# A change to a kernel

A Trainium2 kernel in raw Bass. Each change is traced through the code before it is run; then its result is given, and at the end why.

## The inputs

From the reference program:

~~~python
D_MODEL = 1024
BATCH = 1
SEQ = 512
DEPTH = 2
N_MIXERS = 2
N_MLA_LAYERS = (DEPTH + N_MIXERS - 1) // N_MIXERS
N_RNN_LAYERS = DEPTH // N_MIXERS
N_HEADS = 16
Q_LORA = 384
KV_LORA = 256
QK_NOPE = 64
QK_ROPE = 32
QK_HEAD = QK_NOPE + QK_ROPE
V_HEAD = 64
ROPE_THETA = 10000.0
Q_BLOCK = 128
D_RNN = D_MODEL
RNN_BLOCKS = 4
RNN_BW = D_RNN // RNN_BLOCKS
CONV_W = 4
LRU_C = 8.0
N_EXPERTS = 32
N_GROUPS = 8
EXPERTS_PER_GROUP = N_EXPERTS // N_GROUPS
TOP_K = 2
D_EXPERT = 512
MOE_BLOCK = 128
EPS = 1e-6
kernel_name = "hybrid_mla_rglru_grouped_moe_adaln"
~~~

The reference program's inputs, by name, type and shape:

~~~text
x: float32 [1, 512, 1024]
c: float32 [1, 1024]
positions: int32 [1, 512]
norm_mix: float32 [2, 1024]
norm_ffn: float32 [2, 1024]
w_ada: float32 [2, 1024, 6144]
b_ada: float32 [2, 6144]
mla_w_in: float32 [1, 1024, 672]
mla_q_a_norm: float32 [1, 384]
mla_kv_a_norm: float32 [1, 256]
mla_w_q_b: float32 [1, 384, 1536]
mla_w_kv_b: float32 [1, 256, 2048]
mla_q_norm: float32 [1, 96]
mla_k_norm: float32 [1, 96]
mla_w_o: float32 [1, 1024, 1024]
rnn_w_in: float32 [1, 1024, 2048]
rnn_conv_w: float32 [1, 4, 1024]
rnn_conv_b: float32 [1, 1024]
rnn_lam_f: float32 [1, 1024]
rnn_w_rf: float32 [1, 4, 256, 256]
rnn_b_rf: float32 [1, 1024]
rnn_w_if: float32 [1, 4, 256, 256]
rnn_b_if: float32 [1, 1024]
rnn_lam_b: float32 [1, 1024]
rnn_w_rb: float32 [1, 4, 256, 256]
rnn_b_rb: float32 [1, 1024]
rnn_w_ib: float32 [1, 4, 256, 256]
rnn_b_ib: float32 [1, 1024]
rnn_w_o: float32 [1, 1024, 1024]
w_router: float32 [1024, 32]
router_bias: float32 [32]
moe_w_gu: float32 [2, 32, 1024, 1024]
moe_w_dn: float32 [2, 32, 512, 1024]
~~~

## The kernel

This version passes the check below. Parts that the changes do not touch are left out, as marked.

~~~python
from contextlib import ExitStack
import numpy as np
import concourse.bass as bass
from concourse import mybir
P = 128
F32 = mybir.dt.float32
I32 = mybir.dt.int32
ALU = mybir.AluOpType
ACT = mybir.ActivationFunctionType
AX = mybir.AxisListType
D = 1024
SEQ = 512
KT = D // P
TT = SEQ // P
HALF = 512
H = 16
QL, KVL, ROPE, NOPE, VH = 384, 256, 32, 64, 64
# ... lines 18 to 20 left out
NE, NG, EPG = 32, 8, 4
FE = 512
FT = FE // P
# ... lines 24 to 34 left out
MAX_EXTRA = 28
GROUP = 4
SKIP = 1 << 20
ROWS = 32
TILES = P // ROWS
QD = D // TILES
QF = FE // TILES
# ... lines 42 to 44 left out
CAP = [2, 2, 2, 2, 5, 4, 3, 3, 3] + [2] * (HEAVY - TRIPLE) + [1] * (NE - HEAVY)
FAR_STEP = 8
OVCOL = 85
NCOL = OVCOL + MAX_EXTRA
def column(o, j):
    return o + NE * min(j, 2) + FAR_STEP * max(j - 2, 0)
RUN = ([0, 1, 2, 3, 20, 9, 21, 8, 22, 10, 23, 7, 24, 11, 25, 5, 26, 12, 27, 4, 6]
       + list(range(13, HEAVY)) + [28, 29, 30, 31])
BLOCKS = [(o, j) for o in RUN for j in range(CAP[o])]
NB = len(BLOCKS)
NU = NB // TILES
assert sorted(RUN) == list(range(NE)) and NB == NU * TILES == sum(CAP)
assert max(column(o, j) for o, j in BLOCKS) < OVCOL
assert len({column(o, j) for o, j in BLOCKS}) == NB
ORDER = []
for _o, _j in BLOCKS:
    if _o not in ORDER:
        ORDER.append(_o)
PLACE = {_o: _n for _n, _o in enumerate(ORDER)}
# ... lines 64 to 76 stand in the diff
for _name, _rows in (("norm_mix", 16), ("conv_w", 32), ("conv_b", 8), ("lam_f", 8), ("b_rf", 8),
                     ("b_if", 8), ("lam_b", 8), ("b_rb", 8), ("b_ib", 8)):
# ... lines 79 to 82 left out
STAGES = {}
# ... lines 84 to 86 left out
    STAGES[name] = len(OWNER)
# ... lines 88 to 144 left out
    return who, sum(1 for o in OWNER[:g + 1] if o == who)
def trunk(nc, x, c, positions, norm_mix, norm_ffn, w_ada, b_ada, mla_w_in, mla_q_a_norm, mla_kv_a_norm,
# ... lines 147 to 150 left out
    with ctx:
        def sb(name, shape, dt=F32):
            return ctx.enter_context(nc.sbuf_tensor(name, shape, dt))
        def sem(name):
            return ctx.enter_context(nc.semaphore(name))
        ps = ctx.enter_context(nc.psum_tensor("ps", [P, 8, HALF], F32))
# ... lines 157 to 159 left out
        ring_gu1 = sb("ring_gu1", [P, KT * D])
        ring_gu = (ring_gu0, ring_gu1)
        ring_dn = (ring_dn0, ring_dn1)
        arena = sb("arena", [P, 18944])
        x_tok = sb("x_tok", [P, TT, D])
        gate_bc = sb("gate_bc", [P, 2, D])
        ident = sb("ident", [P, P])
        ones = sb("ones", [P, P])
        before = sb("before", [P, P])
# ... lines 169 to 187 left out
        pos_i = sb("pos_i", [P, TT], I32)
# ... lines 189 to 191 left out
        up_e = sb("up_e", [P, TT, NE])
# ... lines 193 to 217 stand in the diff
                n *= d
            v = t[:, off:off + n]
            if len(dims) == 2:
                v = v.rearrange("p (a b) -> p a b", a=dims[0])
            elif len(dims) == 3:
                v = v.rearrange("p (a b c) -> p a b c", a=dims[0], b=dims[1])
            assert len(dims) < 4
            return v
# ... lines 226 to 245 left out
        mla_small = sb("mla_small", [P, 576])
# ... lines 247 to 259 left out
        mla_big = sb("mla_big", [P, 2 * TT * H + 2 * TT * ROPE])
# ... lines 261 to 303 left out
        ahead = view(arena, 15360, NE, NE)
# ... lines 305 to 311 left out
        slot_i = mla_small[:, 2 * NCOL:3 * NCOL].bitcast(I32)
# ... lines 313 to 315 left out
        acc1_first, acc1_next, acc1_last = view(ring_gu0, 0, 3 * D), view(ring_gu0, 6144, 2 * D), view(arena, 11264, D)
# ... lines 317 to 355 stand in the diff
        def chunk(u, k):
            return slice(k, D, KT) if u else slice(k * P, (k + 1) * P)
        def counts(value):
            return not (isinstance(value, int) and value <= 0)
        def emptied(g):
            who, n = evacuated(g)
            return S["a_free" if who == "A" else "d_free"], n
# ... lines 363 to 366 left out
        def picked_bank(l, t, hf):
            return STAGES[f"picks{l}_{t + hf}"] if t else STAGES[f"picks{l}_0"] + hf
        def in_order(eng, name):
            n = [0]
            def then(ins):
                n[0] += 1
                ins.then_inc(S[name], 1)
                eng.wait_ge(S[name], n[0])
            return then
        def at(i):
            return slice(i, i + 1) if isinstance(i, int) else bass.ds(i, 1)
# ... lines 378 to 384 stand in the diff
        GU = [view(ring_gu1, 0, KT, D), view(ring_gu0, 0, KT, D), view(arena, 0, KT, D)]
        DN = [view(ring_dn0, 0, FT, D), view(ring_dn1, 0, FT, D), view(arena, 8192, FT, D)]
        gu_halves = [arena[:, 0:KT * HALF], arena[:, KT * HALF:KT * D]]
# ... lines 388 to 391 left out
        def ada_buf(n):
            slot = ada_slot(n)
            return view((ring_gu0, ring_gu1)[slot // 2], (slot % 2) * 4096, 4, D)
        def landed(place, l):
            return (place // RING + 1 + IN_SLOT[place % RING] * l) * 16
        def gu_landed(place, l):
# ... lines 398 to 403 stand in the diff
            return moe_w_gu[l, e].rearrange("(p k) n -> p (k n)", k=KT)
# ... lines 405 to 407 left out
        def _(sp):
# ... lines 409 to 442 left out
            for l in range(2):
                if l == 0:
                    sp.wait_ge(S["ada_used"], 12)
                    for r in range(2 * KT):
# ... lines 447 to 463 left out
                        if KT + FT <= r:
                            part = slice((r - KT - FT) * D, (r - KT - FT + 1) * D)
                            sp.dma_start(gu_halves[0][:, part], gu_rows(l, 2)[:, part]).then_inc(S["gu_in2"], 16)
                    sp.wait_ge(S["unit"], STAGES["proj0_7"] + 1)
                    sp.dma_start(GU[0].rearrange("p k n -> p (k n)"), gu_rows(l, 0)).then_inc(S["gu_in0"], 16)
                    sp.wait_ge(S["unit"], STAGES["cond1"] + 3)
                    sp.dma_start(GU[1].rearrange("p k n -> p (k n)"), gu_rows(l, 1)).then_inc(S["gu_in1"], 16)
                    sp.dma_start(DN[1].rearrange("p k n -> p (k n)"), dn_rows(l, 1)).then_inc(S["dn_in1"], 16)
                    sp.wait_ge(S["cond_saved"], 16 * TILES)
# ... lines 473 to 479 stand in the diff
                        load_xb(b)
# ... lines 481 to 485 left out
                    sp.dma_start(GU[1].rearrange("p k n -> p (k n)"), gu_rows(l, 1)).then_inc(S["gu_in1"], 16)
                    sp.dma_start(DN[0].rearrange("p k n -> p (k n)"), dn_rows(l, 0)).then_inc(S["dn_in0"], 16)
                    sp.dma_start(DN[2].rearrange("p k n -> p (k n)"), dn_rows(l, 2)).then_inc(S["dn_in2"], 16)
# ... lines 489 to 509 left out
                sp.wait_ge(S["gu_done"], gone(MORE_PLACE, l))
                sp.wait_ge(S["dn_done"], gone(MORE_PLACE, l))
                with sp.Fori(0, MAX_EXTRA // GROUP) as group:
                    with sp.If(n_more > group * GROUP):
                        with sp.Fori(group * GROUP, group * GROUP + GROUP) as u:
                            e = sp.value_load(more_i[0:1, bass.ds(u, 1)], min_val=0, max_val=NE - 1)
                            sp.wait_ge(o["dn_done"], u + 1)
                            sp.dma_start(GU[0].rearrange("p k n -> p (k n)"), gu_rows(l, e)).then_inc(o["w_in"], 16)
                            sp.dma_start(DN[0].rearrange("p k n -> p (k n)"), dn_rows(l, e)).then_inc(o["w_in"], 16)
# ... lines 519 to 528 stand in the diff
                    load_xb(0)
                    load_gt(0)
                    load_rg(0)
            for i in range(TT):
                sp.wait_ge(S["resid_ready"], 3 * TT + i + 1)
                sp.dma_start(out_rows[i], x_tok[:, i, :]).then_inc(S["out_done"], 16)
            sp.wait_ge(S["out_done"], 16 * TT)
        @block.gpsimd
        def _(pool):
# ... lines 538 to 546 left out
            def iota(t, pattern, base, cm):
                then(g.iota(t, pattern=pattern, base=base, channel_multiplier=cm,
                            allow_small_or_imprecise_dtypes=True))
            iota(down_e[:, :, :], [[0, TT], [-1, NE]], NE, 0)
            iota(up_e[:, :, :], [[0, TT], [1, NE]], 0, 0)
# ... lines 552 to 564 stand in the diff
            pool.wait_ge(S["ada_used"], 12)
            g.memset(acc1_first, 0.0).then_inc(S["acc1_zero"], 1)
            pool.wait_ge(S["acc1_zero"], 1)
            g.dma_start(acc1_first[0:1, :], b_ada[1:2, 0:3 * D]).then_inc(S["acc1_bias"], 16)
# ... lines 569 to 591 left out
            for l in range(2):
                if l == 1:
                    for b in range(NBLK):
# ... lines 595 to 601 left out
                        pool.sem_inc(S["gelu_ready"], 1)
                for i in range(TT):
# ... lines 604 to 669 stand in the diff
            pe.wait_ge(S["pool_const"], 1)
# ... lines 671 to 673 left out
            tr(bank(g)[:, 0:NVROW], vrows[:, :], ident[0:NVROW, 0:NVROW]).then_inc(S["unit"], 1)
            tr(bank(g + 1)[:, 0:48], brows[:, :], ident[0:48, 0:48]).then_inc(S["unit"], 1)
            tr(bank(g + 2)[:, 0:7], mrows[:, :], ident[0:7, 0:7]).then_inc(S["unit"], 1)
# ... lines 677 to 731 left out
                    tile_logits(l, TT - 2).then_inc(S["unit"], 1)
                    tile_transposed(l, TT - 1)
                    fold_logits(l, 0, range(TT - 1))
                    tile_logits(l, TT - 1).then_inc(S["unit"], 1)
# ... lines 736 to 917 left out
            for l in range(2):
# ... lines 919 to 1015 left out
                if l == 0:
                    for last_unit in last_of("cond1", 3):
# ... lines 1018 to 1028 stand in the diff
                    for k in ks:
                        pair = w[:, k, :].rearrange("p (two s f) -> p two s f", two=2, s=TILES)
                        for s_ in range(TILES):
                            last = mm(ps[s_ * ROWS:(s_ + 1) * ROWS, pb, 0:2 * QF].rearrange("p (a b) -> p a b", a=2),
                                      rows[:, k, :], pair[:, :, s_, :], start=(k == 0), stop=(k == KT - 1))
                    return last
                def down(pb, src, w):
                    for f in range(FT):
                        for s_ in range(TILES):
                            last = mm(ps[s_ * ROWS:(s_ + 1) * ROWS, pb, 0:QD], src[:, f * ROWS:(f + 1) * ROWS],
                                      w[:, f, s_ * QD:(s_ + 1) * QD], start=(f == 0), stop=(f == FT - 1))
                    return last
                def block_down(n):
                    o, j = BLOCKS[n]
                    place = PLACE[o]
# ... lines 1044 to 1054 stand in the diff
                    n_more = pe.value_load(more_i[0:1, 31:32], min_val=0, max_val=MAX_EXTRA)
                    with pe.Fori(0, MAX_EXTRA // GROUP) as group:
                        with pe.If(n_more > group * GROUP):
# ... lines 1058 to 1071 stand in the diff
                    if n == TILES:
                        block_down(n - 1)
                        picks_transposed(1)
# ... lines 1075 to 1080 stand in the diff
                    t, q = divmod(n, TILES)
# ... lines 1082 to 1114 stand in the diff
            A = nc.scalar.activation
            act.wait_ge(S["c_in"], 16)
            A(c_act[:, :], c_raw[:, :], ACT.Silu).then_inc(S["c_ready"], 1)
            for name, src in (("norm_mix", norm_mix), ("conv_w", rnn_conv_w[0]),
                              ("conv_b", rnn_conv_b), ("lam_f", rnn_lam_f), ("b_rf", rnn_b_rf), ("b_if", rnn_b_if),
                              ("lam_b", rnn_lam_b), ("b_rb", rnn_b_rb), ("b_ib", rnn_b_ib)):
                r0, rows = VROW[name], VCOUNT[name]
# ... lines 1122 to 1273 left out
            for l in range(2):
# ... lines 1275 to 1327 left out
                    for part, g in mine(f"tile{l}_{i}", 2, "A"):
# ... lines 1329 to 1358 left out
                base = NB * l
# ... lines 1360 to 1377 left out
                def conditioning_in():
                    act.wait_ge(S["cond_saved"], 16 * TILES)
                    chunk_of = lambda ch: cond_dram[2 * ch:2 * ch + 2, :].rearrange("h c -> (h c)")
                    act.dma_start(shift_col[:, 3, :], chunk_of(3).rearrange("(p k) -> p k", k=KT)).then_inc(S["cond_in"], 16)
                    act.dma_start(scale_col[:, 3, :], chunk_of(4).rearrange("(p k) -> p k", k=KT)).then_inc(S["cond_in"], 16)
                    act.dma_start(gate_bc[:, 0, :], chunk_of(2).partition_broadcast(P)).then_inc(S["cond_in"], 16)
                    for s_ in range(TILES):
                        part = slice(s_ * ROWS, (s_ + 1) * ROWS)
                        act.dma_start(gate_bc[part, 1, QD:2 * QD],
                                      chunk_of(5)[s_ * QD:(s_ + 1) * QD].partition_broadcast(ROWS)
                                      ).then_inc(S["cond_in"], 16)
                    act.dma_start(shift_col[:, 2, :], chunk_of(0).rearrange("(p k) -> p k", k=KT)).then_inc(S["cond_in"], 16)
                    act.dma_start(scale_col[:, 2, :], chunk_of(1).rearrange("(p k) -> p k", k=KT)).then_inc(S["cond_in"], 16)
                def more_blocks():
# ... lines 1392 to 1395 left out
                    with act.Fori(0, MAX_EXTRA // GROUP) as group:
                        with act.If(n_more > group * GROUP):
                            with act.Fori(group * GROUP, group * GROUP + GROUP) as ub:
# ... lines 1399 to 1403 left out
                                act.wait_ge(o["gu_done"], ub + 1)
                                A(hsil[:, 0, :], ps[:, 2, 0:QF], ACT.Silu).then_inc(o["sil"], 1)
                for n in range(NB):
                    if n == MORE_BLOCK + 1:
                        more_blocks()
# ... lines 1409 to 1422 stand in the diff
            v = nc.vector
            def ada_half(n):
                ch, hf = divmod(n, 2)
                acc = gate_bc[:, ch % 2, :]
# ... lines 1427 to 1429 left out
                for k in range(4):
                    w = ada_buf(n)[:, k, :]
                    ck = c_act[:, 4 * hf + k:4 * hf + k + 1]
                    if hf == 0 and k == 0:
                        ins = v.tensor_scalar(acc, w, ck, None, ALU.mult)
                    else:
                        ins = v.scalar_tensor_tensor(out=acc, in0=w, scalar=ck, in1=acc, op0=ALU.mult, op1=ALU.add)
# ... lines 1437 to 1705 left out
                (_, g), = mine(f"tile{l}_{i}", 2, "D")
# ... lines 1707 to 1723 left out
            def residual(l):
                if l == 0:
                    dve.wait_ge(S["acc1_bias"], 48)
                for i in range(TT):
                    for hf in range(2):
# ... lines 1729 to 1741 left out
                        ins = v.tensor_tensor(x_tok[:, i, part], x_tok[:, i, part], prod[:, hf, :], ALU.add)
                    ins.then_inc(S["resid_ready"], 1)
            for l in range(2):
                if l == 1:
# ... lines 1746 to 1754 left out
                    def convolution(b):
# ... lines 1756 to 1764 left out
                        for tap in range(4):
                            for m in range(2):
# ... lines 1767 to 1769 left out
                                if tap == 0:
                                    bias = vcols[:, VROW["conv_b"] + ch:VROW["conv_b"] + ch + 1]
                                    ins = v.tensor_scalar(xc[:, m, :], src, w, bias, ALU.mult, ALU.add)
                                else:
                                    ins = v.scalar_tensor_tensor(out=xc[:, m, :], in0=src, scalar=w, in1=xc[:, m, :],
# ... lines 1775 to 1779 left out
                    for b in range(NBLK):
# ... lines 1781 to 1796 left out
                        for dr in range(2):
# ... lines 1798 to 1804 left out
                            for m in range(2):
                                n = 2 * dr + m
                                rev = slice(None, None, -1) if dr else slice(None)
                                ins = v.tensor_tensor_scan(rc_s[:, n, rev], r_s[:, n, rev], i_s[:, n, rev], 0.0,
# ... lines 1809 to 1820 left out
                base = NB * l
                u = 2 * l + 1
                def rows_out(t):
                    dve.wait_ge(S["xT_made"], NU * l + t + 1)
                    if t >= 2:
                        dve.wait_ge(S["gu_done"], base + TILES * (t - 1))
                    for k in range(4, KT):
                        last = v.tensor_scalar(xgT[:, t % 2, k, :], ps[:, 1, (k - 4) * P:(k - 3) * P],
                                               scale_col[:, u, k:k + 1], shift_col[:, u, k:k + 1],
                                               ALU.mult, ALU.add)
# ... lines 1831 to 1845 stand in the diff
                    dve.wait_ge(S["hmid_ready"], base + n + 1)
                    v.transpose(hmidT[:, n % 2, :], hmid[:, n % 2, :].rearrange("p (f k) -> p k f", k=FT)
# ... lines 1848 to 1866 left out
                col = lambda n: rs_small[:, n, :]
# ... lines 1868 to 1889 left out
                def picks_hot(t):
                    for i in range(TT):
                        for e in range(2):
                            ins = v.tensor_scalar(picked_hot[t][:, i, e * 2 * ROWS:(e + 1) * 2 * ROWS],
# ... lines 1894 to 1960 left out
                for k in range(2):
                    ins = v.tensor_tensor(wt8[:, k * TT:(k + 1) * TT], sc8[:, k * TT:(k + 1) * TT], den[:, 0:TT], ALU.mult)
# ... lines 1963 to 1976 left out
                empty, slot = slot_f[:, 0, :], slot_f[:, 1, :]
                dve.wait_ge(S["unit"], gs_ + 1)
                v.tensor_copy(wtab[:, :], bank(gs_)[:, NCOL:2 * NCOL])
                then(v.tensor_scalar(empty, bank(gs_)[:, 0:NCOL], 0.0, float(SKIP), ALU.is_equal, ALU.mult))
                v.scalar_tensor_tensor(out=slot, in0=bank(gs_)[:, 0:NCOL], scalar=-1.0, in1=empty, op0=ALU.add,
# ... lines 1982 to 1989 stand in the diff
                        then(v.tensor_tensor(hit,
                                             cum[0:1, :].rearrange("p (o e) -> p o e", o=1).to_broadcast([1, HALF_EXTRA, NE]),
                                             up_e[0:1, 0, part].rearrange("p (n o) -> p n o", o=1
                                                                          ).to_broadcast([1, HALF_EXTRA, NE]), ALU.is_le))
                        then(v.tensor_reduce(more_f[:, part], hit, AX.X, ALU.add))
                    then(v.tensor_scalar(more_f[:, 0:MAX_EXTRA], more_f[:, 0:MAX_EXTRA], NE - 1.0, None, ALU.min))
                    then(v.tensor_copy(more_i[:, 0:MAX_EXTRA], more_f[:, 0:MAX_EXTRA]))
                    v.tensor_copy(more_i[:, 31:32], cum[0:1, NE - 1:NE]).then_inc(S["more_ready"], 1)
# ... lines 1998 to 2002 left out
                                               op0=ALU.add, op1=ALU.mult).then_inc(S["mod_ready"], 1)
# ... lines 2004 to 2010 stand in the diff
                            with dve.Fori(group * GROUP, group * GROUP + GROUP) as ub:
                                dve.wait_ge(o["sil"], ub + 1)
                                v.tensor_tensor(hmid[:, 0, :], hsil[:, 0, :], ps[:, 2, QF:2 * QF], ALU.mult
                                                ).then_inc(o["hmid"], 1)
                                dve.wait_ge(o["hmid"], ub + 1)
# ... lines 2016 to 2030 stand in the diff
                        more_blocks()
# ... lines 2032 to 2067 stand in the diff
                dve.sem_inc(S["d_free"], 8)
_INS = ['x', 'c', 'positions', 'norm_mix', 'norm_ffn', 'w_ada', 'b_ada', 'mla_w_in', 'mla_q_a_norm', 'mla_kv_a_norm',
# ... lines 2070 to 2091 left out
~~~

## The check

Each version is built for the chip and then run in the instruction-level simulator with its race detector on. The run must end, and the outputs must be finite and agree with the reference within bounds. A version can fail by a data race, a semaphore race, a deadlock, NaN or inf, wrong values, a read of memory that it has not written, or a refusal by the build. The simulator fills memory that was never written with NaN and refuses most reads of bytes that still belong to an earlier tile.

## Change 1, to the kernel above

~~~diff
--- before.py
+++ after.py
@@ -64,13 +64,19 @@
 RING = 3
 IN_SLOT = [len(range(_s, NE, RING)) for _s in range(RING)]
 LAST = {_o: max(n for n, b in enumerate(BLOCKS) if b[0] == _o) for _o in ORDER}
-PLACED = (NB - 2, NB - 1)
-SCATTERS = [len([n for n in range(NB) if n % 4 == r and n not in PLACED]) for r in range(4)]
+NPAIR = NB // 2
+EARLY = TILES
+COMBINED = {n: [((n - TILES) // 2, n % 2)] for n in range(TILES, NB - 4)}
+COMBINED[NB - 4] = [(NPAIR - 4, 0)]
+COMBINED[NB - 3] = [(NPAIR - 4, 1), (NPAIR - 3, 0)]
+COMBINED[NB - 2] = [(NPAIR - 3, 1)]
 MORE_PLACE = 12
 MORE_UNIT = 5
 MORE_SET = MORE_UNIT % 2
 MORE_BLOCK = TILES * MORE_UNIT + TILES - 1
-assert [PLACE[BLOCKS[n][0]] for n in PLACED] == [NE - 2, NE - 1] and (NE - 2) % RING == 0 and MORE_PLACE % RING == 0 and LAST[ORDER[MORE_PLACE]] <= MORE_BLOCK < BLOCKS.index((ORDER[MORE_PLACE + RING], 0))
+assert [PLACE[BLOCKS[n][0]] for n in (NB - 2, NB - 1)] == [NE - 2, NE - 1] and (NE - 2) % RING == 0
+assert sum(COMBINED.values(), []) == [(p, h) for p in range(NPAIR - 2) for h in range(2)]
+assert MORE_PLACE % RING == 0 and LAST[ORDER[MORE_PLACE]] <= MORE_BLOCK < BLOCKS.index((ORDER[MORE_PLACE + RING], 0))
 VROW = {}
 VCOUNT = {}
 _n = 0
@@ -193,25 +199,21 @@
         down_g = sb("down_g", [P, TT, NG])
         keyadd = sb("keyadd", [P, NE])
         pidx = sb("pidx", [P, 1])
-        pquart = sb("pquart", [P, 1])
         row_id = sb("row_id", [P, P])
-        col_id = sb("col_id", [P, P])
+        col_id = sb("col_id", [P, SEQ])
         val = sb("val", [P, 2 * TT])
         rs_small = sb("rs_small", [P, 6, TT])
         wtab = sb("wtab", [P, NCOL])
-        out_idx = sb("out_idx", [P, NCOL], I32)
         tok_idx = sb("tok_idx", [P, NCOL], I32)
         order_i = sb("order_i", [P, 1], I32)
         idx_in = sb("idx_in", [P, 1], I32)
-        idx_out = sb("idx_out", [P, 1], I32)
         more_f = sb("more_f", [1, 32])
         more_i = sb("more_i", [1, 32], I32)
         tick = sb("tick", [P, 1])
         lam_t = sb("lam_t", [P, 4, 2 * KT])
         xn_dram = nc.dram_tensor("xn_dram", [SEQ, D], F32)
-        ys_dram = nc.dram_tensor("ys_dram", [2 * TILES * SEQ, QD], F32)
         cond_dram = nc.dram_tensor("cond_dram", [2 * 6, HALF], F32)
-        xn_dram, ys_dram, cond_dram = xn_dram.ap(), ys_dram.ap(), cond_dram.ap()
+        xn_dram, cond_dram = xn_dram.ap(), cond_dram.ap()
         def view(t, off, *dims):
             n = 1
             for d in dims:
@@ -317,39 +319,39 @@
         acc1 = [acc1_first[:, n * D:(n + 1) * D] for n in range(3)] + [acc1_next[:, n * D:(n + 1) * D] for n in range(2)]
         acc1 = acc1 + [acc1_last]
         xn_moe = view(arena, 12288, TT, D)
-        xg = view(arena, 12288, 2, D)
+        xg = view(arena, 12288, D)
         xgT = view(arena, 14336, 2, KT, P)
         yo = view(arena, 16384, 4, QD)
         hsil = view(arena, 17408, 2, QF)
         hmid = view(arena, 17664, 2, QF)
         hmidT = view(arena, 17920, 2, P)
-        y_tiles = view(ring_gu1, 0, TT, 2 * D)
-        no_rows = view(mla_big, TT * NE, QD)
-        last_token = mla_small[:, 508:510]
-        last_hot = view(arena, 13312, 2, SEQ)
+        tok_f = view(mla_big, TT * NE, NCOL)
+        tok_hot = [view(arena, 13312, SEQ), view(arena, 13824, SEQ), gate_bc[:, 1, HALF:D], view(arena, 18176, SEQ)]
+        more_yo = view(arena, 18688, QD)
+        more_hot = gate_bc[:, 0, 0:HALF]
         lam_c = sb("lam_c", [P, 2, KT])
         lam_m2 = view(lam_t.rearrange("p a b -> p (a b)"), 0, 2, KT)
         first_s = sb("first_s", [P, 4])
         S = {}
         for name in (
                 "x_in", "c_in", "rows_in", "misc_in", "brow_in", "gate_biased", "pool_const", "mrow_set", "scans_done", "c_ready", "ada_in0", "ada_in1",
-                "ada_in2", "ada_in3", "cols_made", "ffn_in", "more_pe", "more_pool",
+                "ada_in2", "ada_in3", "cols_made", "ffn_in", "more_pe",
                 "ada_used", "unit", "a_free", "d_free", "dve_order", "act_order", "pool_order", "pool_step", "cols_set",
                 "mod_ready", "resid_ready", "ss_ready", "rstd_ready", "xn_ready", "w_in_in", "w_qb_in", "w_kvb_in",
                 "w_o_in", "angle_ready", "trig_ready", "lat_stat", "lat_scaled", "sq_ready", "sq_used", "qk_var",
                 "qk_std", "rope_done", "qkn_ready", "qkT_made", "qT_ready", "kT_ready", "s_ready", "nmax_ready",
                 "p_ready", "spread_done", "spread_out", "pT_made", "pT_a", "pT_d", "pv_done", "rrec_ready", "o_done", "router_in",
                 "scores_ready", "route_ready", "pre_ready", "picks_ready", "std_ready", "mix_std", "mix_rstd", "mix_a", "mix_d", "cond_saved", "cond_in", "chosen_ready", "order_ready", "hot_ready", "xn_saved0", "xn_saved1", "xn_saved2", "xn_saved3",
-                "slots_ready", "more_ready", "xg_clear", "gathered0", "gathered1", "scattered0",
-                "scattered1", "scattered2", "scattered3", "gu_in0", "gu_in1", "gu_in2", "dn_in0", "dn_in1", "dn_in2", "gu_done", "dn_done", "xT_made",
+                "slots_ready", "more_ready", "gathered", "tok_hot_ready", "combined", "combine_added",
+                "gu_in0", "gu_in1", "gu_in2", "dn_in0", "dn_in1", "dn_in2", "gu_done", "dn_done", "xT_made",
                 "xT_a", "xT_d", "sil_ready", "hmid_ready", "hmidT_ready", "yo_ready", "stage_in0", "stage_in1",
-                "stage_in2", "stage_used", "acc1_zero", "acc1_bias", "y_in0", "y_in1", "y_in2", "y_in3", "ov_done", "out_done", "zero_set", "zeroed", "last_hot_ready",
+                "stage_in2", "stage_used", "acc1_zero", "acc1_bias", "out_done",
                 "wx_in", "wg_in", "wr_in", "xc_ready", "gz_ready", "gs_ready", "gelu_ready", "t_ready", "p_ready1", "rc_ready", "st_ready",
                 "y_ready", "lam_abs", "lam_exp"):
             S[name] = ctx.enter_context(nc.semaphore(name))
         OV = [{n: ctx.enter_context(nc.semaphore(f"more{l}_{n}")) for n in (
             "w_in", "idx", "gathered", "xT_made", "xT_ready", "gu_done", "sil", "hmid", "hmidT",
-            "dn_done", "yo", "scattered")} for l in range(2)]
+            "dn_done", "yo", "combined", "added")} for l in range(2)]
         block = ctx.enter_context(nc.Block())
         def bank(g):
             return ps[:, BANK[g], :]
@@ -378,7 +380,6 @@
         NORM_XN = (xn_mla, xn_moe, xn_rnn, xn_moe)
         w_ada_v = [w_ada[l].rearrange("(p k) n -> p k n", k=KT) for l in range(2)]
         CHUNKS = (0, 1, 3, 4, 2, 5)
-        y_rows = ys_dram.rearrange("(i p q) d -> i p (q d)", p=P, q=2 * TILES)
         out_rows = out[0].rearrange("(i p) d -> i p d", p=P)
         NSTEP = H * TT
         ADA_STEP = {3: (0, 1, 2)}
@@ -398,6 +399,10 @@
             return landed(place, l) + (16 * (FT + l) if place % RING == RING - 1 else 0)
         def dn_landed(place, l):
             return landed(place, l) + (16 * (FT - 1) if place % RING == 0 else 0)
+        def gu_bank(n):
+            return 5 if n < EARLY and n % 2 else 2
+        def dn_bank(n):
+            return 6 if n < EARLY and n % 2 else 3
         def gone(place, l):
             return NB * l + LAST[ORDER[place]] + 1
         def gu_rows(l, e):
@@ -473,7 +478,7 @@
                     sp.dma_start(gu_halves[1], gu_rows(l, 2)[:, KT * HALF:KT * D]).then_inc(S["gu_in2"], 16)
                     sp.dma_start(DN[2].rearrange("p k n -> p (k n)"), dn_rows(l, 2)).then_inc(S["dn_in2"], 16)
                 else:
-                    sp.wait_ge(S["resid_ready"], 2 * TT)
+                    sp.wait_ge(S["gu_done"], gone(NE - 2, 0))
                     sp.dma_start(w_o, rnn_w_o[0].rearrange("(k p) n -> p k n", p=P)).then_inc(S["w_o_in"], 16)
                     for b in range(1, NBLK):
                         sp.wait_ge(S["unit"], STAGES[f"xb{b - 1}"] + 2)
@@ -519,10 +524,6 @@
                 sp.wait_ge(S["more_pe"], l + 1)
                 for n in range(MORE_PLACE + RING, NE):
                     load_expert(n)
-                sp.wait_ge(S["gu_done"], gone(NE - 2, l))
-                sp.wait_ge(S["ov_done"], l + 1)
-                for i in range(TT):
-                    sp.dma_start(y_tiles[:, i, :], y_rows[i]).then_inc(S[f"y_in{i}"], 16)
                 if l == 0:
                     sp.wait_ge(S["gu_done"], gone(NE - RING, l))
                     sp.wait_ge(S["dn_done"], gone(NE - RING, l))
@@ -552,13 +553,11 @@
             iota(down_g[:, :, :], [[0, TT], [-1, NG]], NG, 0)
             iota(val[:, :], [[1, 2], [2 * P, TT]], 1, 2)
             iota(row_id[:, :], [[0, TILES], [1, ROWS]], 0, 0)
-            iota(col_id[:, :], [[1, P]], 0, 0)
+            iota(col_id[:, :], [[1, SEQ]], 0, 0)
             iota(pidx[:, :], [[0, 1]], 0, 1)
             iota(keyadd[:, :], [[-1, NE]], NE - 1, 0)
             for e in range(FIXED):
                 then(g.memset(keyadd[:, e:e + 1], float(32768 << (FIXED - 1 - e))))
-            for q in range(TILES):
-                then(g.memset(pquart[q * ROWS:(q + 1) * ROWS, :], float(q)))
             for n in range(RH):
                 then(g.memset(inv_freq[:, n:n + 1], float(np.float32(10000.0 ** (-n / RH)))))
             g.memset(eps[:, :], EPS).then_inc(S["pool_const"], 1)
@@ -604,66 +603,33 @@
                     pool.wait_ge(S[f"xn_saved{i}"], 16 * (l + 1))
                 pool.wait_ge(S["slots_ready"], l + 1)
                 def gather(t):
-                    pool.wait_ge(S["xT_made"], NU * l + t - 1)
+                    pool.wait_ge(S["xT_made"], NU * l + (1 if t == 2 else t))
                     for q in range(TILES):
                         col = column(*BLOCKS[TILES * t + q])
                         part = slice(q * ROWS, (q + 1) * ROWS)
-                        g.indirect_dma_start(xg[part, t % 2, :], None, xn_dram,
+                        g.indirect_dma_start(xg[part, :], None, xn_dram,
                                              bass.IndirectOffsetOnAxis(ap=tok_idx[0:ROWS, col:col + 1], axis=0),
-                                             bounds_check=SEQ - 1, oob_is_err=False).then_inc(S[f"gathered{t % 2}"], 16)
-                def scatter(n):
-                    col = column(*BLOCKS[n])
-                    pool.wait_ge(S["yo_ready"], NB * l + n + 1)
-                    g.indirect_dma_start(ys_dram, bass.IndirectOffsetOnAxis(ap=out_idx[:, col:col + 1], axis=0),
-                                         yo[:, n % 4, :], None, bounds_check=2 * TILES * SEQ - 1,
-                                         oob_is_err=False).then_inc(S[f"scattered{n % 4}"], 16)
-                gather(2)
-                def scatter_unit(t, ahead):
-                    for n in range(TILES * t, TILES * (t + 1)):
-                        if n in PLACED:
-                            continue
-                        scatter(n)
-                        if n % TILES == 0 and ahead and 0 < t < NU - 2:
-                            gather(t + 2)
-                for t in range(MORE_UNIT):
-                    scatter_unit(t, True)
-                scatter_unit(MORE_UNIT, False)
+                                             bounds_check=SEQ - 1, oob_is_err=False).then_inc(S["gathered"], 16)
+                for t in range(2, MORE_UNIT + 2):
+                    gather(t)
                 o = OV[l]
                 pool.wait_ge(S["more_ready"], l + 1)
+                pool.wait_ge(S["xT_made"], NU * l + MORE_UNIT + 2)
                 n_more = pool.value_load(more_i[0:1, 31:32], min_val=0, max_val=MAX_EXTRA)
                 with pool.Fori(0, MAX_EXTRA // GROUP) as group:
                     with pool.If(n_more > group * GROUP):
                         with pool.Fori(group * GROUP, group * GROUP + GROUP) as u:
                             g.tensor_copy(idx_in[0:ROWS, :], tok_idx[0:ROWS, bass.ds(u + OVCOL, 1)]).then_inc(o["idx"], 1)
-                            g.tensor_copy(idx_out[:, :], out_idx[:, bass.ds(u + OVCOL, 1)]).then_inc(o["idx"], 1)
-                            pool.wait_ge(o["idx"], u * 2 + 2)
+                            pool.wait_ge(o["idx"], u + 1)
                             pool.sem_inc(S["pool_step"], 1)
-                            g.indirect_dma_start(xg[0:ROWS, MORE_SET, :], None, xn_dram,
+                            g.indirect_dma_start(xg[0:ROWS, :], None, xn_dram,
                                                  bass.IndirectOffsetOnAxis(ap=idx_in[0:ROWS, :], axis=0),
                                                  bounds_check=SEQ - 1, oob_is_err=False).then_inc(o["gathered"], 16)
-                            pool.wait_ge(o["yo"], u + 1)
+                            pool.wait_ge(o["gathered"], u * 16 + 16)
+                            pool.wait_ge(o["xT_made"], u + 1)
                             pool.sem_inc(S["pool_step"], 1)
-                            g.indirect_dma_start(ys_dram, bass.IndirectOffsetOnAxis(ap=idx_out[:, :], axis=0),
-                                                 yo[:, 0, :], None, bounds_check=2 * TILES * SEQ - 1,
-                                                 oob_is_err=False).then_inc(o["scattered"], 16)
-                            pool.wait_ge(o["gathered"], u * 16 + 16)
-                            pool.wait_ge(o["scattered"], u * 16 + 16)
-                            pool.sem_inc(S["pool_step"], 1)
-                pool.wait_ge(S["scattered0"], 16 * (NB // 4 * l + MORE_UNIT + 1))
-                pool.sem_inc(S["more_pool"], 1)
-                gather(MORE_UNIT + 2)
-                g.memset(no_rows, 0.0).then_inc(S["zero_set"], 1)
-                pool.wait_ge(S["zero_set"], l + 1)
-                for n in PLACED:
-                    col = column(*BLOCKS[n])
-                    g.indirect_dma_start(ys_dram, bass.IndirectOffsetOnAxis(ap=out_idx[:, col:col + 1], axis=0), no_rows, None,
-                                         bounds_check=2 * TILES * SEQ - 1, oob_is_err=False).then_inc(S["zeroed"], 16)
-                for t in range(MORE_UNIT + 1, NU):
-                    scatter_unit(t, True)
-                for r in range(4):
-                    pool.wait_ge(S[f"scattered{r}"], 16 * SCATTERS[r] * (l + 1))
-                pool.wait_ge(S["zeroed"], 32 * (l + 1))
-                g.memset(tick[:, :], 0.0).then_inc(S["ov_done"], 1)
+                for t in range(MORE_UNIT + 2, NU):
+                    gather(t)
         @block.tensor
         def _(pe):
             mm, tr = nc.tensor.matmul, nc.tensor.transpose
@@ -1018,11 +984,11 @@
                         pe.wait_ge(*emptied(last_unit))
                 base = NB * l
                 def rows_transposed(t):
-                    pe.wait_ge(S[f"gathered{t % 2}"], (len(range(2 + t % 2, NU, 2)) * l + t // 2) * 16 * TILES)
+                    pe.wait_ge(S["gathered"], ((NU - 2) * l + t - 1) * 16 * TILES)
                     pe.wait_ge(S["xT_a"], NU * l + t)
                     pe.wait_ge(S["xT_d"], NU * l + t)
                     for k in range(KT):
-                        last = tr(ps[:, k // 4, (k % 4) * P:(k % 4 + 1) * P], xg[:, t % 2, chunk(1, k)],
+                        last = tr(ps[:, k // 4, (k % 4) * P:(k % 4 + 1) * P], xg[:, chunk(1, k)],
                                   ident[:, :])
                     last.then_inc(S["xT_made"], 1)
                 def gate_up(pb, rows, w, ks):
@@ -1044,11 +1010,32 @@
                     pe.wait_ge(S["hmidT_ready"], base + n + 1)
                     if j == 0:
                         pe.wait_ge(S[f"dn_in{place % RING}"], dn_landed(place, l))
-                    if base + n >= 2:
+                    if n >= EARLY:
+                        pe.wait_ge(S["yo_ready"], base + n)
+                    elif base + n >= 2:
                         pe.wait_ge(S["yo_ready"], base + n - 1)
-                    down(5 + n % 2, hmidT[:, n % 2, :], DN[place % RING]).then_inc(S["dn_done"], 1)
+                    down(dn_bank(n), hmidT[:, n % 2, :], DN[place % RING]).then_inc(S["dn_done"], 1)
+                def to_tokens(bank0, cols, i, blocks):
+                    for b, (hot, rows) in enumerate(blocks):
+                        for q in range(TILES):
+                            part = slice(q * ROWS, (q + 1) * ROWS)
+                            last = mm(ps[:, bank0 + q, cols * QD:(cols + 1) * QD], hot[part, i * P:(i + 1) * P], rows[part, :],
+                                      start=(b == 0), stop=(b == len(blocks) - 1))
+                    return last
+                def pair_of(p):
+                    return [(tok_hot[n % 4], yo[:, n % 4, :]) for n in (2 * p, 2 * p + 1)]
+                def combine(p, half):
+                    at_ = 2 * (NPAIR * l + p) + half
+                    if at_:
+                        pe.wait_ge(S["combine_added"], 2 * at_)
+                    if half == 0:
+                        pe.wait_ge(S["yo_ready"], base + 2 * p + 2)
+                        pe.wait_ge(S["tok_hot_ready"], base + 2 * p + 2)
+                    for i in (2 * half, 2 * half + 1):
+                        last = to_tokens(4, i % 2, i, pair_of(p))
+                    last.then_inc(S["combined"], 1)
                 def block_first(n):
-                    return n in (0, TILES, MORE_BLOCK + 1)
+                    return n in (0, TILES, MORE_BLOCK + 1, NB - 1)
                 def more_blocks():
                     o = OV[l]
                     pe.wait_ge(S["more_ready"], l + 1)
@@ -1058,14 +1045,19 @@
                             with pe.Fori(group * GROUP, group * GROUP + GROUP) as u:
                                 pe.wait_ge(o["gathered"], u * 16 + 16)
                                 for k in range(KT):
-                                    last = tr(ps[:, k // 4, (k % 4) * P:(k % 4 + 1) * P], xg[:, MORE_SET, chunk(1, k)], ident[:, :])
+                                    last = tr(ps[:, k // 4, (k % 4) * P:(k % 4 + 1) * P], xg[:, chunk(1, k)], ident[:, :])
                                 last.then_inc(o["xT_made"], 1)
                                 pe.wait_ge(o["xT_ready"], u + 1)
                                 pe.wait_ge(o["w_in"], u * 32 + 32)
                                 gate_up(2, xgT[:, MORE_SET, :, 0:ROWS], GU[0], range(KT)).then_inc(o["gu_done"], 1)
                                 pe.wait_ge(o["hmidT"], u + 1)
-                                down(5, hmidT[:, 0, :], DN[0]).then_inc(o["dn_done"], 1)
+                                down(3, hmidT[:, 0, :], DN[0]).then_inc(o["dn_done"], 1)
                                 pe.wait_ge(o["yo"], u + 1)
+                                for half in range(2):
+                                    for i in (2 * half, 2 * half + 1):
+                                        last = to_tokens(4, i % 2, i, [(more_hot, more_yo)])
+                                    last.then_inc(o["combined"], 1)
+                                    pe.wait_ge(o["added"], u * 2 + half + 1)
                     pe.sem_inc(S["more_pe"], 1)
                 pe.sem_inc(OV[l]["dn_done"], 1)
                 for n in range(NB):
@@ -1075,6 +1067,7 @@
                     if n == MORE_BLOCK + 1:
                         block_down(n - 1)
                         pe.wait_ge(S["yo_ready"], base + n)
+                        pe.wait_ge(S["combine_added"], 4 * NPAIR * l + 2 * (n - TILES))
                         more_blocks()
                     o, j = BLOCKS[n]
                     place = PLACE[o]
@@ -1082,33 +1075,41 @@
                     if q == 0:
                         pe.wait_ge(S["xT_a"], NU * l + t + 1)
                         pe.wait_ge(S["xT_d"], NU * l + t + 1)
+                    if n == NB - 1:
+                        combine(NPAIR - 2, 0)
+                        block_down(n - 1)
+                        combine(NPAIR - 2, 1)
                     if j == 0:
                         pe.wait_ge(S[f"gu_in{place % RING}"], gu_landed(place, l))
-                    if base + n >= 2:
+                    if n >= EARLY:
+                        pe.wait_ge(S["hmid_ready"], base + n)
+                    elif base + n >= 2:
                         pe.wait_ge(S["hmid_ready"], base + n - 1)
                     mine_rows = xgT[:, t % 2, :, q * ROWS:(q + 1) * ROWS]
-                    gate_up(2 + n % 2, mine_rows, GU[place % RING], range(KT // 2))
+                    gate_up(gu_bank(n), mine_rows, GU[place % RING], range(KT // 2))
                     if q == TILES - 2 and t and t + 1 < NU:
                         rows_transposed(t + 1)
-                    gate_up(2 + n % 2, mine_rows, GU[place % RING], range(KT // 2, KT)).then_inc(S["gu_done"], 1)
+                    gate_up(gu_bank(n), mine_rows, GU[place % RING], range(KT // 2, KT)).then_inc(S["gu_done"], 1)
                     if n == TILES - 1:
                         slots_products()
                         pick_rows(1, 1)
+                    if n == TILES:
+                        pe.wait_ge(*emptied(picked_bank(l, 1, 1)))
+                        pe.wait_ge(*emptied(STAGES[f"slots{l}"]))
+                        pe.wait_ge(S["yo_ready"], base + TILES)
+                    for p, half in COMBINED.get(n, []):
+                        combine(p, half)
                     if not block_first(n):
                         block_down(n - 1)
                 block_down(NB - 1)
-                pe.wait_ge(S["last_hot_ready"], 2 * (l + 1))
+                pe.wait_ge(S["tok_hot_ready"], base + NB)
                 pe.wait_ge(S["yo_ready"], base + NB)
                 for bk in range(8):
                     pe.wait_ge(*emptied(before_in_bank(STAGES[f"last{l}"] + bk)))
+                added = 4 * NPAIR * l + 4 * (NPAIR - 1)
                 for i in range(TT):
-                    for b, n in enumerate(PLACED):
-                        for q in range(TILES):
-                            part = slice(q * ROWS, (q + 1) * ROWS)
-                            last = mm(ps[:, TILES * (i % 2) + q, (i // 2) * QD:(i // 2 + 1) * QD],
-                                      last_hot[part, b, i * P:(i + 1) * P], yo[part, n % 4, :],
-                                      start=(b == 0), stop=(b == 1))
-                    last.then_inc(S["unit"], 2)
+                    pe.wait_ge(S["combine_added"], added + max(i - 1, 0))
+                    to_tokens(4 * ((i + 1) % 2), 0, i, pair_of(NPAIR - 1)).then_inc(S["unit"], 2)
         @block.scalar
         def _(act):
             then = in_order(act, "act_order")
@@ -1409,14 +1410,15 @@
                     if n == TILES:
                         picks_out(1, 1)
                         rows_out(1)
-                        if l == 0:
-                            conditioning_in()
+                    if l == 0 and n == MORE_BLOCK + TILES:
+                        act.wait_ge(S["more_pe"], 1)
+                        conditioning_in()
                     if n % TILES == TILES - 1 and n >= TILES and n // TILES + 1 < NU:
                         rows_out(n // TILES + 1)
                     act.wait_ge(S["gu_done"], base + n + 1)
                     if base + n >= 2:
                         act.wait_ge(S["hmid_ready"], base + n - 1)
-                    A(hsil[:, n % 2, :], ps[:, 2 + n % 2, 0:QF], ACT.Silu).then_inc(S["sil_ready"], 1)
+                    A(hsil[:, n % 2, :], ps[:, gu_bank(n), 0:QF], ACT.Silu).then_inc(S["sil_ready"], 1)
         @block.vector
         def _(dve):
             then = in_order(dve, "dve_order")
@@ -1831,15 +1833,13 @@
                     last.then_inc(S["xT_d"], 1)
                 def down_out(n):
                     col = column(*BLOCKS[n])
-                    if SCATTERS[n % 4] * l + n // 4:
-                        dve.wait_ge(S[f"scattered{n % 4}"], (SCATTERS[n % 4] * l + n // 4) * 16)
                     dve.wait_ge(S["dn_done"], base + n + 1)
-                    v.scalar_tensor_tensor(out=yo[:, n % 4, :], in0=ps[:, 5 + n % 2, 0:QD], scalar=wtab[:, col:col + 1],
+                    v.scalar_tensor_tensor(out=yo[:, n % 4, :], in0=ps[:, dn_bank(n), 0:QD], scalar=wtab[:, col:col + 1],
                                            in1=gate_bc[:, 1, l * QD:(l + 1) * QD], op0=ALU.mult, op1=ALU.mult
                                            ).then_inc(S["yo_ready"], 1)
                 def hmid_out(n):
                     dve.wait_ge(S["sil_ready"], base + n + 1)
-                    v.tensor_tensor(hmid[:, n % 2, :], hsil[:, n % 2, :], ps[:, 2 + n % 2, QF:2 * QF], ALU.mult
+                    v.tensor_tensor(hmid[:, n % 2, :], hsil[:, n % 2, :], ps[:, gu_bank(n), QF:2 * QF], ALU.mult
                                     ).then_inc(S["hmid_ready"], 1)
                     if base + n >= 2:
                         dve.wait_ge(S["dn_done"], base + n - 1)
@@ -1982,8 +1982,9 @@
                                        op1=ALU.add).then_inc(S["d_free"], 1)
                 dve.wait_ge(S["d_free"], evacuated(gs_)[1])
                 then(v.tensor_copy(slot_i, slot))
-                v.tensor_scalar(tok_idx[:, :], slot_i, 1, None, ALU.logical_shift_right)
-                v.tensor_scalar(out_idx[:, :], slot, float(TILES), pquart[:, :], ALU.mult, ALU.add).then_inc(S["slots_ready"], 1)
+                v.tensor_scalar(tok_idx[:, :], slot_i, 1, None, ALU.logical_shift_right).then_inc(S["slots_ready"], 1)
+                dve.wait_ge(S["slots_ready"], l + 1)
+                then(v.tensor_copy(tok_f, tok_idx[:, :]))
                 def more_set():
                     for half in range(2):
                         part = slice(half * HALF_EXTRA, (half + 1) * HALF_EXTRA)
@@ -2004,7 +2005,6 @@
                 def more_blocks():
                     o = OV[l]
                     dve.wait_ge(S["more_ready"], l + 1)
-                    dve.wait_ge(S["scattered0"], 16 * (NB // 4 * l + MORE_UNIT + 1))
                     n_more = dve.value_load(more_i[0:1, 31:32], min_val=0, max_val=MAX_EXTRA)
                     with dve.Fori(0, MAX_EXTRA // GROUP) as group:
                         with dve.If(n_more > group * GROUP):
@@ -2016,15 +2016,27 @@
                                 v.transpose(hmidT[:, 0, :], hmid[:, 0, :].rearrange("p (f k) -> p k f", k=FT)
                                             ).then_inc(o["hmidT"], 1)
                                 dve.wait_ge(o["dn_done"], ub + 2)
-                                v.scalar_tensor_tensor(out=yo[:, 0, :], in0=ps[:, 5, 0:QD],
+                                v.scalar_tensor_tensor(out=more_yo, in0=ps[:, 3, 0:QD],
                                                        scalar=wtab[:, bass.ds(ub + OVCOL, 1)],
-                                                       in1=gate_bc[:, 1, l * QD:(l + 1) * QD], op0=ALU.mult, op1=ALU.mult
-                                                       ).then_inc(o["yo"], 1)
-                    dve.wait_ge(S["more_pool"], l + 1)
-                def y_added(i):
-                    dve.wait_ge(S[f"y_in{i}"], 16 * (l + 1))
-                    for choice in range(2):
-                        then(v.tensor_tensor(x_tok[:, i, :], x_tok[:, i, :], y_tiles[:, i, choice * D:(choice + 1) * D], ALU.add))
+                                                       in1=gate_bc[:, 1, l * QD:(l + 1) * QD], op0=ALU.mult, op1=ALU.mult)
+                                v.tensor_scalar(more_hot, col_id[:, :], tok_f[:, bass.ds(ub + OVCOL, 1)], None, ALU.is_equal
+                                                ).then_inc(o["yo"], 1)
+                                for half in range(2):
+                                    dve.wait_ge(o["combined"], ub * 2 + half + 1)
+                                    for i in (2 * half, 2 * half + 1):
+                                        last = tile_added(4, i % 2, i)
+                                    last.then_inc(o["added"], 1)
+                def tile_added(bank0, cols, i):
+                    by_quarter = x_tok[:, i, :].rearrange("p (q d) -> p q d", q=TILES)
+                    return v.tensor_tensor(by_quarter, by_quarter, ps[:, bank0:bank0 + TILES, cols * QD:(cols + 1) * QD], ALU.add)
+                def added(p, half):
+                    dve.wait_ge(S["combined"], 2 * ((NPAIR - 1) * l + p) + half + 1)
+                    for i in (2 * half, 2 * half + 1):
+                        tile_added(4, i % 2, i).then_inc(S["combine_added"], 1)
+                def tokens_hot(n):
+                    c_ = column(*BLOCKS[n])
+                    v.tensor_scalar(tok_hot[n % 4], col_id[:, :], tok_f[:, c_:c_ + 1], None, ALU.is_equal
+                                    ).then_inc(S["tok_hot_ready"], 1)
                 for n in range(NB):
                     if n == MORE_BLOCK + 1:
                         down_out(n - 1)
@@ -2032,36 +2044,35 @@
                     if n == TILES:
                         down_out(n - 1)
                         rows_out(1)
-                    if n == TILES + 2:
-                        more_set()
-                    if l == 0 and n == 3 * TILES:
+                        for early in range(TILES - 1):
+                            tokens_hot(early)
+                    if l == 0 and n == 2 * MORE_BLOCK:
                         conditioning_set()
                     if n % TILES == TILES - 1 and n >= TILES and n // TILES + 1 < NU:
                         rows_out(n // TILES + 1)
-                    if n == NB - TILES:
-                        for b, at_block in enumerate(PLACED):
-                            c_ = column(*BLOCKS[at_block])
-                            then(v.tensor_copy(last_token[:, b:b + 1], tok_idx[:, c_:c_ + 1]))
-                            for i in range(TT):
-                                ins = v.tensor_scalar(last_hot[:, b, i * P:(i + 1) * P], col_id[:, :], float(i * P),
-                                                      last_token[:, b:b + 1], ALU.add, ALU.is_equal)
-                            ins.then_inc(S["last_hot_ready"], 1)
                     if n == NB - 1:
+                        added(NPAIR - 2, 0)
                         down_out(n - 1)
+                        added(NPAIR - 2, 1)
                     if n >= TILES:
                         hmid_out(n)
+                    for p, half in COMBINED.get(n, []):
+                        added(p, half)
                     if n not in (0, TILES, MORE_BLOCK + 1, NB - 1):
                         down_out(n - 1)
-                y_added(0)
+                    if n == TILES + 1:
+                        more_set()
+                        dve.wait_ge(S["more_ready"], l + 1)
+                        tokens_hot(n - 2)
+                    if n > TILES:
+                        tokens_hot(n - 1)
+                tokens_hot(NB - 1)
                 down_out(NB - 1)
-                y_added(1)
-                y_added(2)
-                y_added(3)
                 for i in range(TT):
-                    dve.wait_ge(S["unit"], STAGES[f"last{l}"] + 8)
-                    by_quarter = x_tok[:, i, :].rearrange("p (q d) -> p q d", q=TILES)
-                    v.tensor_tensor(by_quarter, by_quarter, ps[:, TILES * (i % 2):TILES * (i % 2 + 1), (i // 2) * QD:(i // 2 + 1) * QD],
-                                    ALU.add).then_inc(S["resid_ready"], 1)
+                    dve.wait_ge(S["unit"], STAGES[f"last{l}"] + 2 * (i + 1))
+                    tile_added(4 * ((i + 1) % 2), 0, i).then_inc(S["combine_added"], 1)
+                    dve.wait_ge(S["combine_added"], 4 * NPAIR * l + 4 * (NPAIR - 1) + i + 1)
+                    dve.sem_inc(S["resid_ready"], 1)
                     if l == 0 and 0 < i < TT - 1:
                         mix_inverse(i - 1)
                 dve.wait_ge(S["resid_ready"], TT * (2 * l + 2))
~~~

### Trace

1. Hunks in order.
- Constants: `NPAIR`, `EARLY`, `COMBINED`, new asserts.
- Buffers: `col_id` grows to [P,512]; `pquart`, `out_idx`, `idx_out`, `ys_dram` go.
- Views: one `xg`; new `tok_f`, `tok_hot[0..3]`, `more_yo`, `more_hot`. Semaphores `gathered`, `tok_hot_ready`, `combined`, `combine_added`, `o["combined"]`, `o["added"]`.
- `y_rows` goes; `gu_bank`, `dn_bank` arrive.
- SP: `w_o` waits `gu_done`; the `y_tiles` loads go.
- Pool: longer iota, no scatters, single-buffer gathers.
- PE: `to_tokens`/`combine` into banks 4-7, overflow loop, last pair.
- ACT: `conditioning_in` moves; Silu bank.
- DVE: `tok_f`, `tokens_hot`, `added`, final adds.

2. Constants. `RUN` must cover 0..31, so HEAVY=20; `CAP` has 32 entries, so TRIPLE=9; NB=26+22+12=60, NU=15, NPAIR=30, MORE_BLOCK=23. `COMBINED`: 4→(0,0), 5→(0,1), 55→(25,1), 56→(26,0), 57→(26,1),(27,0), 58→(27,1). That is pairs 0..27 in order, as the assert wants.

3. Counts. Pairs 0..28 give 58 `combined` per layer, matching `2 * ((NPAIR - 1) * l + p) + half + 1`. `combine_added` gets 29·4=116 plus 4 final adds =120=`4 * NPAIR`. `combine` waits 120l+4p+2·half, every add before it. At n=24 PE waits 120l+40; blocks 4..23 gave 20 halves, 40 increments. `tok_hot_ready`: 3 at n=4, blocks 3 and 4 at n=5, 54 for n=6..59, then block 59: 60, in block order.

4. Can PE and DVE wait on each other?
- n=4: PE needs `yo_ready` 4, `tok_hot_ready` 2; DVE runs `down_out(3)`, `rows_out(1)`, `tokens_hot(0..2)` before `added(0,0)`.
- n=6: pair 1 needs 4 and 4, given by n=5.
- n=57: pair 27 needs 56; DVE step 56 ends with `down_out(55)`, `tokens_hot(55)`.
- n=59: `combine(28,0)` needs 58 (step 58); `block_down(58)` needs `hmidT_ready` 59 (step 58); DVE runs `added(28,0)`, `down_out(58)`, `added(28,1)`, `hmid_out(59)`, the mirror of PE.
Each wait is supplied by an earlier DVE step or earlier in the same step.

5. Are `yo` and `tok_hot` slots overwritten while PE reads them? At step n DVE writes slot (n-1)%4, which held block n-5. At n=5 that is block 0, last read by `combine(0,1)`; `added(0,1)` waits `combined` 2 first. For even n, block n-5 finished at n-1. At n=24 `down_out(23)` comes first and replaces block 19, whose pair 9 was added at n=23. At 57 block 56 replaces 52 after `added(26,1)`; at 59 block 58 replaces 54 after `added(27,1)`. The `combined` wait closes each case.

6. PSUM banks. The Trainium skill, "PSUM — Partial Sum Buffer", says two engines, or two row tiles, must not meet in one bank, and that a start flag clears bits, not data. Row tile q writes bank `bank0 + q` alone. Groups i%2=0 and 1 share banks but run one after the other, so the first sum stays readable. Bank 2: n=2 waits `hmid_ready` 1, n≥4 waits `base + n`; DVE reads only after `sil_ready`. Bank 3: n≥4 waits `yo_ready` `base + n`. Before the first combine, bank 5 is freed by `hmid_ready` 4, bank 6 by `yo_ready` 4, the picks and slots banks by the two `emptied` waits. The `BANK` table is left out, so bank 5 at n=1 against stages before the loop is not decided here.

7. Last pair. i=0 takes banks 4-7 after 116; i=1 takes banks 0-3 after `yo_ready` 60, which follows `hmid_out(59)` and `down_out(59)`; banks 0 and 1 were freed by `xT_a`/`xT_d` 15 at n=56. i=2 waits 117, i=3 waits 118, the adds of tiles 0 and 1. DVE waits `unit` +2, +4, +6, +8. `resid_ready` is raised only after the wait on the add's own increment.

8. Same-engine read after write on `x_tok`. Two adds on one tile always have PE between them: `combine_added` or `o["added"]`, then matmuls, then `combined` or `unit`. `tok_f` is copied after `dve.wait_ge(S["slots_ready"], l + 1)` and closed with `then`.

9. Single `xg`. `gather(2)` waits `xT_made` 1, as before; `gather(3)` waits 3, the transpose of unit 2; `gather(14)` waits 14. PE waits (13l+t-1)·64: 64 for t=2, 832 for t=14. The next four DMAs are issued only after that transpose, so no other increment can meet the wait. Overflow gathers wait `xT_made` 7 (unit 6, at n=22); each trip ends on `o["gathered"]` and `o["xT_made"]`, which guard `idx_in` and `xg`; `gather(7)` follows, read at n=26.

10. Can an empty slot bring NaN, now that zero one-hot rows multiply `yo`? An empty slot has index SKIP>>1, the gather skips it, and the row keeps arena 12288..13312, written earlier as `picked_hot[0]` and routing values or by a gather. Its `yo` is finite and matches no `col_id` in 0..511, so it adds 0. A filled slot is 2·token+choice; the shift gives the token, and partition group q holds columns q·256, which land in bank q and quarter q of `by_quarter`.

11. Overflow loop. PE enters after `yo_ready` 24 and `combine_added` 40, so banks 2-7 are free. `o["yo"]` sits on the `more_hot` write, issued after `more_yo`; the PSUM page states VectorE's queue is strict FIFO. PE waits `o["added"]` 2u+1 and 2u+2 before reusing banks 4-7. `more_hot` is `gate_bc[:, 0, 0:512]`; `conditioning_in` rewrites it at n=27 after `more_pe` 1, raised after PE's last `o["added"]` wait. In layer 1 `residual(1)` has read that gate long before.

12. New views. `tok_hot[0]`, `[1]` cover 13312..14336, below `xgT`; first written after `rows_out(1)` has waited `xT_made` 2. `tok_hot[2]` is `gate_bc[:, 1, 512:1024]`, clear of the gates at 0:512. `tok_hot[3]` starts at 18176 where `hmidT` ends, and is first written after `more_ready`; `more_yo` ends at 18944, the arena's size. `tok_f` spans 128..241 of 384. Each is written before its `tok_hot_ready` or `o["yo"]` increment. Other tenants of these bytes, and the wait on `xn_saved1`, are left out.

13. Removed blocks. `scattered*`, `more_pool`, `ov_done`, `y_in*`, `zeroed`, `last_hot_ready` lose both increments and printed waits. `w_o` waits `gu_done` 59, the last read of `GU[0]` (place 30) in `ring_gu1`, which `y_tiles` no longer fills; the view of `w_o` is left out. SBUF grows about 1 KiB (1536 bytes added, 452 and two columns removed); the total cannot be formed. All new matmul operands are fp32 SBUF; `tile_added` has one PSUM input.

14. Forecast. No fault follows from the printed lines: counts agree, slots and banks are guarded, empty slots add zero. The riskiest new access is the first combine into banks 4-7 at n=4, closed by the two `emptied` waits and `pe.wait_ge(S["yo_ready"], base + TILES)`. What remains possible is a data race through a left-out tenant of `tok_hot` or `tok_f`. The version should pass.

Verdict before the run: it passes the check (chance of passing: 72 in 100).

### Result

The version passed the check. It also gave the right result on a Trainium2 chip.

## Why change 1 passed

A near version failed with a data race:

~~~text
RaceCondition: Single-core race (core 0)
WRITE(arena) without proper synchronization with prior op READ(arena) which is DVE instruction #541, but this WRITE is only synchronized with DVE instructions through #540.
Prior Instruction I-15666 : DVE TensorCopy wait:S[dve_order]>=179 out=[dt.int32@more_i_set+31:[[32, 1], [1, 1]]] in=[dt.float32@arena_set+18399:[[18944, 1], [1, 1]]]  update:S[more_ready]++1
[cut]
~~~

From that version to this one:

~~~diff
--- before.py
+++ after.py
@@ -2063,4 +2063,5 @@
                     if n == TILES + 1:
                         more_set()
+                        dve.wait_ge(S["more_ready"], l + 1)
                         tokens_hot(n - 2)
                     if n > TILES:
~~~

The weak place is `tok_hot[3]`, `view(arena, 18176, SEQ)`, which spans arena columns 18176..18687. This change added it; the kernel above had no such writer behind `more_set`.

`more_set` ends with `v.tensor_copy(more_i[:, 31:32], cum[0:1, NE - 1:NE]).then_inc(S["more_ready"], 1)`. The message names that copy: output `more_i_set+31`, input `arena_set+18399`, update `more_ready`. So the last element of `cum` lies inside `tok_hot[3]`.

At n=5 the next VectorE instruction is `tokens_hot(n - 2)`, block 3, which writes `tok_hot[3]` on all partitions. The message is cut before the writer, so this is the likely pair. The earlier instructions of `more_set` are closed by `then(...)`, which fits "through #540". The last copy, #541, has no `then`.

The deciding rule comes from the message: here a VectorE write needed a wait or an explicit drain after an earlier VectorE read of the same bytes, and program order did not count as one. `dve.wait_ge(S["more_ready"], l + 1)` supplies it, because the increment sits on the reading copy itself.

The Trainium skill, "VectorE: DVE Perf Modes", reports stale same-engine reads after a write; it does not say what a write after a read does. The near version on a chip: not run.

The trace in hindsight. Step 12 touched the deciding line, noting that `tok_hot[3]` "is first written after `more_ready`", but did not say what the wait protects, since the view of `cum` is left out. Step 14 ranked the first combine as riskiest; its residual doubt, a left-out tenant of `tok_hot`, was the real risk.

Step 10 is false in "index SKIP>>1": an empty slot is 0 − 1 + SKIP, so the index is 524287, not 524288. It is still skipped.

Steps 6, 12 and 13 rested on left-out lines (`BANK`, other tenants, the `w_o` view, the space total). Step 11 took the completion of `more_yo` from queue order. The pass and the chip result settle these for the tested inputs; whether those inputs enter the overflow loop of step 11 is not shown.

To carry over. When a change places a new view in a shared scratch buffer, list the older views in those columns and check that the first write is ordered after their last read or write, by a wait that covers it or an explicit drain, also when reader and writer are neighbours on VectorE. Look hardest at the last instruction of an ordered chain, which may signal another semaphore and have no wait behind it.
